# A change to a kernel

A Trainium2 kernel in raw Bass. Each change is traced through the code before it is run; then its result is given, and at the end why.

## The inputs

From the reference program:

~~~python
D_MODEL = 1024
BATCH = 1
SEQ = 256
DEPTH = 2
N_MIXERS = 2
N_RG_LAYERS = (DEPTH + 1) // 2
N_NSA_LAYERS = DEPTH // 2
RMS_EPS = 1e-6
D_FF = 4 * D_MODEL
D_RNN = D_MODEL
RG_BLOCKS = 4
RG_BLOCK_W = D_RNN // RG_BLOCKS
CONV_W = 4
RG_C = 8.0
N_HEADS = 16
HEAD_DIM = D_MODEL // N_HEADS
N_KV_GROUPS = 4
HEADS_PER_GROUP = N_HEADS // N_KV_GROUPS
CMP_LEN = 32
CMP_STRIDE = 16
CMP_RATIO = CMP_LEN // CMP_STRIDE
SLC_LEN = 64
N_SELECT = 16
WINDOW = 512
Q_BLOCK = 128
Q_COLS = N_HEADS * HEAD_DIM
KV_COLS = N_KV_GROUPS * HEAD_DIM
GATE_COLS = 3 * N_HEADS
NSA_IN_COLS = Q_COLS + 6 * KV_COLS + GATE_COLS
ALIBI_MAX = 8.0
NEG_INF = -1e30
FORCE_BONUS = 1e4
CHUNK = 64
N_A = DEPTH // 2
N_B = DEPTH - N_A
ALPHA = (2.0 * DEPTH) ** 0.25
BETA = (8.0 * DEPTH) ** -0.25
A_HEAD_DIM = 64
A_HEADS = D_MODEL // A_HEAD_DIM
LORA_W = 64
LORA_A = 64
LORA_G = 128
GN_EPS = 64e-5
B_HEAD_DIM = 64
B_HEADS = D_MODEL // (2 * B_HEAD_DIM)
SUBLN_EPS = 1e-5
REL_BUCKETS = 32
REL_MAX_DIST = 128
def setup_inputs(seed=0):
    out = dict(first_inputs(seed))
    for name, value in second_inputs(seed + 1).items():
        if name != "x":
            out[name + "_2"] = value
    return out
def setup_inputs(seed=0):
    import zlib
    import numpy as np
    out = dict(_drawn_inputs(seed))
    spreads = {}
    factors = {'norm_mix': 4.052,
     'norm_final': 2.861,
     'rg_b_a': 8.0,
     'rg_b_x': 8.0,
     'nsa_b_gate': 51.377,
     'nsa_pe_k': 60.474,
     'nsa_pe_v': 39.862,
     'a_w1_2': 5.345,
     'a_w2_2': 5.247,
     'a_a0_2': 6.697,
     'a_lnx_g_2': 16.612,
     'a_lnx_b_2': 44.118,
     'b_lam_2': 3.976,
     'b_subln_g_2': 5.523,
     'norm_ffn': 3.864}
    for name, (base, spread) in spreads.items():
        noise = np.random.default_rng([zlib.crc32(name.encode()), seed]).standard_normal(out[name].shape)
        drawn = base * np.exp(spread * noise) if base else spread * noise
        out[name] = __import__('jax').numpy.asarray(drawn.astype(out[name].dtype))
    for name, factor in factors.items():
        out[name] = (out[name] * factor).astype(out[name].dtype)
    return out
~~~

## The kernel

This version passes the check below. Parts that the changes do not touch are left out, as marked.

~~~python
import math
from contextlib import ExitStack
import concourse.bass as bass
import numpy as np
from concourse import mybir
P = 128
D = 1024
T = 256
NC = D // P
FF = 4 * D
TILE = 4096
RING = 3
RMS_EPS = 1e-6
LN_EPS = 1e-5
GN_EPS = 64e-5
# ... lines 16 to 20 left out
DH = 64
CMP_LEN, CMP_STRIDE = 32, 16
NCMP = T // CMP_STRIDE - 1
CH = 64
NT = T // CH
# ... lines 26 to 29 left out
NORMS = 9
# ... lines 31 to 67 left out
TURN, BANK, USE = {}, [], []
def _turns(name, n, first=None):
    TURN[name] = len(BANK)
# ... lines 71 to 115 left out
for _n, _w in [("w_k", 4), ("w_h", 1), ("a_h", 1), ("g_h", 1), ("w_z", 4), ("a_z", 4), ("kk", 1), ("g_z", 4), ("kk_b", 4),
               ("w_r", 4), ("w_v", 4), ("bonus", 4), ("vt", 4), ("gram_b", 8), ("gram_l", 4), ("bt", 4),
               ("gram_k", 8), ("kt", 4)]:
# ... lines 119 to 122 left out
for _t in range(NT):
    _turns(("wkv", _t), 4 if _t < NT - 1 else 3)
for _n, _w in [("gn_m", 4), ("gn_v", 1), ("gn_b", 4)]:
# ... lines 126 to 128 left out
for _n, _w in [("da_v", 4), ("da_q", 4), ("da_k", 4), ("bias", 6)]:
# ... lines 130 to 149 left out
def build(nc, weights, params, consts, rows, heads, t5, x_in, out):
# ... lines 151 to 157 left out
    with ctx:
        def sb(name, shape, dt=f32):
            return ctx.enter_context(nc.sbuf_tensor(name, shape, dt))
# ... lines 161 to 163 left out
        work = sb("work", [P, 17, NC * T])
        x = sb("x", [P, 2, D])
# ... lines 166 to 169 left out
        nst = sb("nst", [P, 20 * 2 * NORMS])
        zeros = sb("zeros", [P, P], bf16)
        def over(name, i, shape):
            return nc.alloc_sbuf_tensor_at(name, shape, f32r, offset=work_at + 4 * NC * T * i)
        psum = ctx.enter_context(nc.psum_tensor("psum", [P, 8, 512], f32))
# ... lines 175 to 180 left out
        spread_at = (con_at + 4 * (T + 2 * 2 * 8 * NCMP + 2 - D)) // 32 * 32
        spread = nc.alloc_sbuf_tensor_at("spread", [16, D], f32, offset=spread_at)
# ... lines 183 to 210 left out
        SM_NLAM, SM_GSUB, SM_LAM, SM_BGATE, SM_SP = 560, 562, 564, 566, 568
        SM_HALF_A, SM_HALF_X = 624, 632
# ... lines 213 to 219 stand in the diff
        def units(i):
            return work[:, i, :].rearrange("p (c n t) -> p c n t", c=NC, n=NT)
        rw_y = units(RW_Y)
        rw_ar = work[:, 4:6, :].rearrange("p a f -> p (a f)").rearrange("p (c n a t) -> p c n a t", c=NC, n=NT, a=2)
        rw_gk = work[:, 2:4, :].rearrange("p a f -> p (a f)").rearrange("p (c n t) -> p c n t", c=NC, n=NT)
        rw_gb = work[:, 8:10, :].rearrange("p a f -> p (a f)").rearrange("p (c n t) -> p c n t", c=NC, n=NT)
        rw_s = work[:, RW_X, 0:512].rearrange("p (c i) -> p c i", c=NC)
        rw_g = work[:, RW_X, 512:1024].rearrange("p (c i) -> p c i", c=NC)
        rw_u = work[:, RW_X, 1024:1536].rearrange("p (c i) -> p c i", c=NC)
        head_rstd = small[0:16, 0:T]
# ... lines 230 to 240 left out
        sems = {}
        def sig(name):
# ... lines 243 to 248 stand in the diff
        params_in = sig("params_in")
        x_loaded = [sig(f"x_loaded{th}") for th in range(2)]
# ... lines 251 to 263 left out
        def bank(q, n=512):
            return psum[:, BANK[q], 0:n]
        def bank2(q, a=2):
            return psum[:, BANK[q], :].rearrange("p (a t) -> p a t", a=a)
# ... lines 268 to 271 left out
        def read_out(eng, q):
            eng.wait_ge(bank_taken[BANK[q]], USE[q] + 1)
# ... lines 274 to 288 left out
        class Count:
            def __init__(self, eng):
                self.eng, self.n, self.last = eng, {}, None
            def done(self, ins, name):
                self.n[name] = self.n.get(name, 0) + 1
                self.last = name
                ins.then_inc(sig(name), 1)
            def taken(self, ins, q):
                self.last = f"bank_taken{BANK[q]}"
                self.n[self.last] = USE[q] + 1
                ins.then_inc(bank_taken[BANK[q]], 1)
            def settle(self):
                self.eng.wait_ge(sig(self.last), self.n[self.last])
        block = ctx.enter_context(nc.Block())
        @block.sync
        def _(sp):
# ... lines 305 to 309 left out
            sp.dma_start(scales[:, 0, :], bass.AP(rows.tensor, 0, [[0, P], [1, D]])).then_inc(sig("first_row_in"), 16)
# ... lines 311 to 329 left out
        def _(pe):
            mm = nc.tensor.matmul
            def open_bank(q):
                if USE[q]:
                    pe.wait_ge(bank_taken[BANK[q]], USE[q])
            def idle(q, n):
                for _ in range(n):
                    mm(bank(q), zeros[:, :], view(zeros[:, 0:1], [[0, 512]]), start=True, stop=True)
# ... lines 338 to 703 left out
            def lora_up(q, w, at, n, out_rows, src, ready):
                pe.wait_ge(sig("mixed"), 4 * ready)
                open_bank(q)
                for k in range(NC):
                    last = mm(psum[out_rows, BANK[q], 0:T], w[:, at + k * n:at + k * n + n], src[:, k, :],
                              start=(k == 0), stop=(k == NC - 1))
                last.then_inc(bank_filled, 1)
            def lora_down(q0, w, at, rows, hid, hid_turn):
                read_out(pe, hid_turn)
                for m in range(NC):
# ... lines 714 to 716 left out
                    last = mm(bank2(q)[:, m % 2, :], w[rows, at + m * P:at + m * P + P], hid,
# ... lines 718 to 728 left out
            def head_rows(q, src, ready, counts):
                open_bank(q)
                for c in range(NC):
                    if c % 2 == 0:
                        pe.wait_ge(sig(ready), counts[c // 2])
                    last = mm(psum[0:16, BANK[q], 0:T], cst("head")[:, 14 - 2 * c:30 - 2 * c], src[:, c, :],
                              start=(c == 0), stop=(c == NC - 1))
                last.then_inc(bank_filled, 1)
            def head_spread(q0):
                for c in range(NC):
# ... lines 739 to 741 left out
                    last = mm(bank2(q)[:, c % 2, :], spread[:, c * P:c * P + P], head_rstd, start=True, stop=True)
                    if c % 2:
                        last.then_inc(bank_filled, 1)
            def per_unit(q, c0, fn, width):
                open_bank(q)
                for c in range(c0, c0 + 512 // (NT * width)):
                    for tc in range(NT):
                        for hf in range(2):
                            at = ((c - c0) * NT + tc) * width
                            lhsT, rhs = fn(half(hf), c, tc)
                            last = mm(psum[half(hf), BANK[q], at:at + width], lhsT, rhs, start=True, stop=True)
# ... lines 753 to 766 left out
            lora_down(TURN["w_z"], w, 2048, slice(0, 64), lora_h[0:64, 0, :], TURN["w_h"])
            lora_down(TURN["a_z"], w, 2048, slice(64, 128), lora_h[64:128, 0, :], TURN["a_h"])
# ... lines 769 to 775 stand in the diff
                    pe.wait_ge(sig("r_split"), k // 2 + 1)
            def v_in(k):
# ... lines 778 to 797 left out
            for i in range(4):
                per_unit(TURN["bt"] + i, 2 * i, swap(chunks(RW_B)), CH)
            for c in range(NC):
                per_unit(TURN["gram_k"] + c, c, lambda hf, c, tc: (
                    chunks(RW_K)[hf, c, tc * CH:tc * CH + CH],
                    rw_ar[hf, c, tc, :, :].rearrange("p a t -> p (a t)")), 2 * CH)
            for i in range(4):
                per_unit(TURN["kt"] + i, 2 * i, swap(chunks(RW_K)), CH)
            for l in range(1, LEVELS):
                pe.wait_ge(sig("inv_masked"), l)
                for i in range(4):
# ... lines 809 to 811 left out
                    else:
                        pe.wait_ge(sig("inv_first"), 2)
                    per_unit(TURN[("inv_t", l)] + i, 2 * i, lambda hf, c, tc: (
                        units(RW_LM)[hf, c, tc, :], units(RW_X)[hf, c, tc, :]), CH)
                for i in range(4):
                    read_out(pe, TURN[("inv_t", l)] + i)
                    if l < LEVELS - 1:
                        per_unit(TURN[("inv_xy", l)] + 2 * i, 2 * i, lambda hf, c, tc: (
                            rw_y[hf, c, tc, :], units(RW_T1)[hf, c, tc, :]), CH)
                        per_unit(TURN[("inv_xy", l)] + 2 * i + 1, 2 * i, lambda hf, c, tc: (
                            units(RW_T1)[hf, c, tc, :], rw_y[hf, c, tc, :]), CH)
                    else:
                        per_unit(TURN[("inv_xy", l)] + i, 2 * i, lambda hf, c, tc: (
                            units(RW_T1)[hf, c, tc, :], rw_y[hf, c, tc, :]), CH)
            for i in range(4):
                read_out(pe, TURN[("inv_xy", LEVELS - 1)] + i)
                read_out(pe, TURN["vt"] + i)
                read_out(pe, TURN["bt"] + i)
                read_out(pe, TURN["kt"] + i)
            for c in range(NC):
                read_out(pe, TURN["gram_k"] + c)
            for tc in range(NT):
                q = TURN[("wkv", tc)]
                def heads(q, terms, first=True, final=True):
                    if first:
                        open_bank(q)
                    for c in range(NC):
                        for i, term in enumerate(terms):
                            for hf in range(2):
                                lhsT, rhs = term(half(hf), c)
                                last = mm(psum[half(hf), BANK[q], c * CH:c * CH + CH], lhsT, rhs,
# ... lines 843 to 846 left out
                state, y = q + 2, q + 3 if tc < NT - 1 else q + 2
                heads(q, [lambda hf, c: (rw_gk[hf, c, tc, 0:CH], units(RW_VT)[hf, c, tc, :])], True, tc == 0)
                heads(y, [lambda hf, c: (units(RW_VT)[hf, c, tc, :], rw_gk[hf, c, tc, CH:2 * CH])], True, False)
# ... lines 850 to 855 left out
                if tc < NT - 1:
                    heads(state, [lambda hf, c: (units(RW_KT)[hf, c, tc, :], units(RW_VT)[hf, c, tc, :])], True, False)
                read_out(pe, q + 1)
                if tc < NT - 1:
                    heads(state, [lambda hf, c: (units(RW_BT)[hf, c, tc, :], rw_u[hf, c, :])], False, True)
                heads(y, [lambda hf, c: (rw_u[hf, c, :], rw_gb[hf, c, tc, CH:2 * CH])], False, True)
            read_out(pe, TURN[("wkv", NT - 1)] + 2)
            head_sums(TURN["gn_m"], buf(RW_YO))
            head_rows(TURN["gn_v"], chunks(RW_TMP2), "gn_sq", [1, 2, 3, 4])
            open_bank(TURN["gn_b"])
            idle(TURN["gn_b"], 8)
            pe.wait_ge(sig("gn_rstd"), 1)
# ... lines 868 to 881 left out
            for i in range(6):
                q = TURN["bias"] + i
# ... lines 884 to 932 left out
        def _(act):
# ... lines 934 to 936 left out
            def filled(q):
                act.wait_ge(bank_filled, q + 1)
# ... lines 939 to 949 left out
            def stat(i, th, at=0):
                at += 20 * (2 * i + th)
                return nst[:, at:at + 1]
            def square(i, th, n):
                if i:
                    read_out(act, ACC[i][(th, n)])
                else:
                    act.wait_ge(x_loaded[th], 16)
# ... lines 958 to 965 stand in the diff
                done(A(act_split[:, 4 * n:4 * n + 4, 0, P * th:P * th + P], bank2(q, 4), ACT.Copy), "acts_high")
            def norm(i, next_tile=None):
                def out(th):
                    for n in range(2):
                        if i == 4:
                            q = TR[4][(th, n)]
                            filled(q)
                            taken(A(chunks(RW_X8)[:, 4 * n:4 * n + 4, P * th:P * th + P], bank2(q, 4), ACT.Copy), q)
# ... lines 974 to 1005 left out
            def mlp(layer, next_tile):
# ... lines 1007 to 1010 left out
                def first_high(th):
                    q = TURN[("up", layer, 0)] + 1 + 2 * th
                    filled(q)
                    done(A(up_split[:, :, 0, P * th:P * th + P], bank2(q, 4), ACT.Copy), "first_high")
# ... lines 1015 to 1031 left out
                    elif next_tile:
                        split(next_tile)
            def values_high(dst, src, i, ready, name):
# ... lines 1035 to 1041 stand in the diff
            act.wait_ge(params_in, 16)
            act.wait_ge(sig("conv_padded"), 1)
            def conv_in(i):
                q = TURN[f"rg_x{i // 2}"] + i % 2
                filled(q)
                A(rg_xp[:, 2 * i:2 * i + 2, 3:3 + T], bank2(q), ACT.Copy)
                for m in range(2):
                    c = 2 * i + m
                    ins = A(chunks(RG_XC)[:, c, :], bank2(q)[:, m, :], ACT.Identity, scale=col("conv_w", 24 + c),
                            bias=col("conv_b", c))
# ... lines 1052 to 1061 left out
            taken(A(tv_rows[0:8, :], psum[0:8, BANK[q], 0:384], ACT.Copy), q)
# ... lines 1063 to 1070 left out
            def output_branch(i):
                q = TURN[("rg_y", i)]
                filled(q)
                taken(A(chunks(RG_Y)[:, 2 * i:2 * i + 2, :], bank2(q), ACT.Copy), q)
            def gates_in(i):
                for blk in (2 * i, 2 * i + 1):
                    for g, (dst, bias) in enumerate(((RG_R, "b_a"), (RG_I, "b_x"))):
                        q = TURN[("rg_gates", i)] + 2 * (blk % 2) + g
                        filled(q)
                        for m in range(2):
                            c = 2 * blk + m
                            ins = A(chunks(dst)[:, c, :], bank2(q)[:, m, :], ACT.Tanh, scale=0.5,
                                    bias=small[:, (SM_HALF_A if g == 0 else SM_HALF_X) + c:][:, 0:1])
                        taken(ins, q)
            def decay(i):
                a, x2, u = (buf(b)[:, 1024 * i:1024 * i + 1024] for b in (RG_A, RG_R, RG_U))
                act.wait_ge(sig("rg_rate"), i + 1)
                done(A(a, x2, ACT.Exp, scale=-1.0), "rg_decay")
# ... lines 1089 to 1099 left out
            for i in range(2):
                act.wait_ge(sig("rg_sq"), i + 1)
                u = buf(RG_U)[:, i * 1024:i * 1024 + 1024]
                done(A(u, u, ACT.Sqrt, scale=0.25), "rg_root")
# ... lines 1104 to 1108 left out
            taken(A(chunks(RG_Y)[:, 2:4, :], bank2(q), ACT.Gelu_apprx_tanh), q)
            values_high(xc_split, xc_raw, 0, "hy_raw", "hy_high")
            values_high(xc_split, xc_raw, 1, "hy_raw", "hy_high")
            for i in (2, 3):
                q = TURN[("rg_y", i)]
                filled(q)
                taken(A(chunks(RG_Y)[:, 2 * i:2 * i + 2, :], bank2(q), ACT.Gelu_apprx_tanh), q)
# ... lines 1116 to 1121 stand in the diff
            norm(2)
            split("nsa_c")
            w_gate = col("w_gate", 0, 8 * 48)
# ... lines 1125 to 1130 left out
            for kv in range(2):
                q = TURN["c_in"] + kv
                filled(q)
                taken(A(c_in[:, kv, :, :], bank2(q), ACT.Copy), q)
            q = TURN["lam"]
            filled(q)
            taken(A(small[:, SM_LAM:SM_LAM + 2], bank(q, 2), ACT.Exp, scale=float(D)), q)
            split("nsa_q1")
            def queries(i):
                q = TURN["q"] + i
                filled(q)
                taken(A(chunks(NSA_Q)[:, 2 * i:2 * i + 2, :], bank2(q), ACT.Copy, scale=DH ** -0.5), q)
# ... lines 1143 to 1150 left out
            taken(A(c_hid[:, 1, :], bank(q)[:, 32:32 + 2 * NCMP], ACT.Gelu_apprx_tanh), q)
            q = TURN["gate"]
            filled(q)
# ... lines 1154 to 1159 stand in the diff
            act.wait_ge(sig("c_logits"), 1)
            done(A(c_s, c_s, ACT.Exp), "c_exp")
            q = TURN["k"] + 1
            filled(q)
            taken(A(nsa_k[:, 1, :, :], bank2(q), ACT.Copy), q)
            for j in range(12):
# ... lines 1166 to 1169 left out
                if j < 8:
                    for th in range(2):
                        for u in (2 * j, 2 * j + 1):
                            read_out(act, TURN[("score", j)] + 2 * th + u % 2)
                            for br in range(2):
                                s = nsa_s[:, u % 6, th, br, 0:P * (th + 1)]
                                at = (u % 6) * 4 + th * 2 + br
                                ins = A(s, s, ACT.Exp, scale=-1.0, bias=small[:, SM_MAX + at:SM_MAX + at + 1],
# ... lines 1178 to 1192 left out
            mlp(1, None)
            norm(4)
            for i in range(4):
# ... lines 1196 to 1201 stand in the diff
            q = TURN["a_h"]
            filled(q)
            taken(A(lora_h[64:128, 0, :], psum[64:128, BANK[q], 0:T], ACT.Copy), q)
# ... lines 1205 to 1211 left out
            def sigmoids(name, dst, bias):
                for c in range(NC):
                    q = TURN[name] + c // 2
                    filled(q)
                    ins = A(chunks(dst)[:, c, :], bank2(q)[:, c % 2, :], ACT.Sigmoid, bias=col(bias, c))
                    if c % 2:
                        taken(ins, q)
            sigmoids("w_z", RW_SIG, "w0")
# ... lines 1220 to 1228 stand in the diff
                filled(q)
                taken(A(chunks(RW_G)[:, 2 * i:2 * i + 2, :], bank2(q), ACT.Copy), q)
            for i in range(4):
# ... lines 1232 to 1234 left out
            done(A(buf(RW_P), buf(RW_LC), ACT.Exp, scale=-KAPPA), "decay_p")
            act.wait_ge(sig("log_decay"), 2)
            done(A(buf(RW_SIG), buf(RW_SIG), ACT.Exp, scale=-KAPPA), "decay_prev")
            done(A(buf(RW_LC), buf(RW_LC), ACT.Exp, scale=KAPPA), "decay_inv")
            def receptance(i):
                q = TURN["w_r"] + i
                filled(q)
                taken(A(chunks(RW_R)[:, 2 * i:2 * i + 2, :], bank2(q), ACT.Copy), q)
# ... lines 1243 to 1249 left out
            for i in range(4):
                q = TURN["w_v"] + i
                taken(A(chunks(RW_V)[:, 2 * i:2 * i + 2, :], bank2(q), ACT.Copy), q)
            act.wait_ge(sig("decayed"), 4)
            for name, dst in (("vt", RW_VT), ("bt", RW_BT), ("kt", RW_KT)):
# ... lines 1255 to 1258 left out
            for l in range(1, LEVELS):
                for i in range(4):
                    q = TURN[("inv_t", l)] + i
                    filled(q)
                    taken(A(buf(RW_T1)[:, i * 512:i * 512 + 512], bank(q), ACT.Copy), q)
                if l < 5:
                    split("rw_o0", [l - 1])
            for tc in range(NT):
# ... lines 1267 to 1271 left out
                y = q + 3 if tc < NT - 1 else q + 2
                filled(y)
                taken(A(chunks(RW_YO)[:, :, tc * CH:tc * CH + CH],
                       bank(y).rearrange("p (c i) -> p c i", c=NC), ACT.Copy), y)
            for i in range(4):
# ... lines 1277 to 1284 stand in the diff
            norm(5, "up2_0")
            mlp(2, "da_v0")
            norm(6)
            split("da_v1")
            def feature_major(name, dst, i, scale=1.0):
                q = TURN[name] + i
                filled(q)
                taken(A(chunks(dst)[:, 2 * i:2 * i + 2, :], bank2(q), ACT.Copy, scale=scale), q)
# ... lines 1293 to 1298 left out
            feature_major("da_q", DA_Q, 0, DH ** -0.5)
            feature_major("da_q", DA_Q, 1, DH ** -0.5)
            split("da_k0")
            feature_major("da_q", DA_Q, 2, DH ** -0.5)
            feature_major("da_q", DA_Q, 3, DH ** -0.5)
# ... lines 1304 to 1309 left out
            for u in range(14):
                if u < 8:
                    for sub in range(2):
                        act.wait_ge(sig("da_logits"), 2 * u + sub + 1)
                        for th in range(2):
                            s = da_s[:, u % 4, sub, P * th:P + T * th]
                            at = (u % 4) * 4 + sub * 2 + th
                            ins = A(s, s, ACT.Exp, bias=small[:, SM_MAX + at:SM_MAX + at + 1],
# ... lines 1318 to 1335 left out
                if u >= 7 and u % 2 == 1:
                    i = (u - 7) // 2
                    act.wait_ge(sig("da_recip"), i + 1)
                    done(A(da_rstd[:, i % 2, :], da_rstd[:, i % 2, :], ACT.Sqrt), "da_rstd")
                if u >= 8 and u % 2 == 0:
                    values_high(act_split, act_raw, (u - 8) // 2, "o_raw", "o_high")
            values_high(act_split, act_raw, 3, "o_raw", "o_high")
            split("da_o1")
            norm(7, "up3_0")
            mlp(3, None)
            norm(8)
        @block.vector
        def _(dve):
# ... lines 1349 to 1351 left out
            def filled(q):
                dve.wait_ge(bank_filled, q + 1)
            def step(ins):
                done(ins, "vector_step")
# ... lines 1356 to 1362 left out
            def stat(i, th, at, n=1):
                at += 20 * (2 * i + th)
                return nst[:, at:at + n]
            def add_in(i, th, n):
                q = ACC[i][(th, n)]
                filled(q)
                if i < 5:
                    taken(V.tensor_tensor(xt(th, n), xt(th, n), bank(q), ALU.add), q)
                else:
                    taken(V.scalar_tensor_tensor(xt(th, n), xt(th, n), ALPHA, bank(q), ALU.mult, ALU.add), q)
# ... lines 1373 to 1389 stand in the diff
                                                    scales[:, 0, 512 * n:512 * n + 512], ALU.subtract, ALU.mult))
            def apply(i, th):
                dve.wait_ge(sig("norm_rstd"), 2 * i + th + 1)
                for n in range(2):
                    f = slice(512 * n, 512 * n + 512)
                    if i < 5:
                        dst = xt(th, n) if i == 4 else buf(XN)[:, D * th + 512 * n:D * th + 512 * n + 512]
                        ins = V.scalar_tensor_tensor(dst, xt(th, n), stat(i, th, 15), scales[:, 0, f],
                                                     ALU.mult, ALU.mult)
                    else:
                        settle()
                        ins = V.scalar_tensor_tensor(xt(th, n), xt(th, n), stat(i, th, 15), scales[:, 1, f],
                                                     ALU.mult, ALU.add)
                    done(ins, "out_ready" if i == 8 else "normed")
            def acts_low(i, th, n):
# ... lines 1405 to 1407 left out
                taken(V.tensor_tensor(act_split[:, c, 1, t], bank2(q, 4), act_split[:, c, 0, t].bitcast(f32),
# ... lines 1409 to 1445 left out
            def mlp(layer, next_tile):
# ... lines 1447 to 1450 left out
                def first_low(th):
# ... lines 1452 to 1454 left out
                    taken(V.tensor_tensor(up_split[:, :, 1, t], bank2(q, 4), up_split[:, :, 0, t].bitcast(f32),
# ... lines 1456 to 1478 left out
            def values_low(dst, src, i, ready, name):
                dve.wait_ge(sig(ready), i + 1)
# ... lines 1481 to 1486 stand in the diff
            sp, s1, s2, s4 = (small[:, SM_SP + 8 * i:SM_SP + 8 * i + 8] for i in (0, 3, 4, 6))
            step(V.tensor_scalar(s4, col("lam", 0, 8), -1.0, None, ALU.mult))
# ... lines 1489 to 1491 left out
            step(V.tensor_scalar(s1, sp, 2.0, None, ALU.add))
            settle()
            step(V.reciprocal(s2, s1))
# ... lines 1495 to 1501 left out
            def conv(i):
                read_out(dve, TURN[f"rg_x{i // 2}"] + i % 2)
                for j in (2, 1, 0):
                    if j < 2:
                        settle()
                    for c in (2 * i, 2 * i + 1):
                        xc = chunks(RG_XC)[:, c, :]
                        ins = V.scalar_tensor_tensor(xc, rg_xp[:, c, j:j + T], col("conv_w", 8 * j + c), xc,
                                                     ALU.mult, ALU.add)
# ... lines 1511 to 1529 left out
            def rate(i):
# ... lines 1531 to 1533 left out
                done(V.scalar_tensor_tensor(r4, r4, 1.0, view(small[:, SM_SP + 8 + 4 * i:], [[1, 4], [0, T]]),
                                            ALU.add, ALU.mult), "rg_rate")
            def gated_input(i):
# ... lines 1537 to 1539 left out
                step(V.scalar_tensor_tensor(buf(RG_I)[:, s], buf(RG_I)[:, s], 1.0, buf(RG_XC)[:, s],
                                            ALU.add, ALU.mult))
            def decay_square(i):
                s = slice(i * 1024, i * 1024 + 1024)
                dve.wait_ge(sig("rg_a2"), i + 1)
                done(V.scalar_tensor_tensor(buf(RG_U)[:, s], buf(RG_R)[:, s], 1.0, buf(RG_U)[:, s],
                                            ALU.add, ALU.mult), "rg_sq")
# ... lines 1547 to 1554 left out
            for i in range(2):
# ... lines 1556 to 1559 left out
                for c in range(4 * i, 4 * i + 4):
                    ins = V.tensor_tensor_scan(chunks(RG_H)[:, c, :], chunks(RG_A)[:, c, :], chunks(RG_U)[:, c, :],
                                               0.0, ALU.mult, ALU.add)
# ... lines 1563 to 1643 left out
            def factors(j):
# ... lines 1645 to 1647 left out
                step(V.reciprocal(sums, sums))
# ... lines 1649 to 1652 left out
            def compressed_logits():
                for hf in range(2):
# ... lines 1655 to 1657 left out
                    taken(V.tensor_tensor(s, bank(q, 256).rearrange("p (a n) -> p a n", n=16)[:, :, 0:NCMP],
                                          cst("cmp_bias").rearrange("p (h a n) -> p h a n", h=2, n=NCMP)[:, hf, :, :],
                                          ALU.add), q)
# ... lines 1661 to 1664 left out
            def compressed_probs():
                dve.wait_ge(sig("c_exp"), 1)
                step(V.tensor_reduce(csum, c_s, AX.X, ALU.add))
                settle()
                step(V.reciprocal(csum, csum))
# ... lines 1670 to 1713 left out
            def mix(i, dst, name):
                for c in range(NC):
                    ins = V.scalar_tensor_tensor(dst(c), chunks(RW_XX)[:, c, :], col("mu", 8 * i + c),
                                                 chunks(RW_X8)[:, c, :], ALU.mult, ALU.add)
# ... lines 1718 to 1734 left out
            for i in range(4):
                read_out(dve, TURN["w_z"] + i)
                for c in (2 * i, 2 * i + 1):
                    ins = V.tensor_tensor_scan(chunks(RW_LC)[:, c, :], cst("seg"), chunks(RW_SIG)[:, c, :], 0.0,
                                               ALU.mult, ALU.add)
# ... lines 1740 to 1751 stand in the diff
                kk = buf(RW_KK)[:, 512 * i:512 * i + 512]
                filled(q)
                taken(V.tensor_tensor(kk, kk, bank(q), ALU.mult), q)
# ... lines 1755 to 1758 left out
            for c in range(NC):
                ins = V.tensor_scalar(chunks(RW_TMP)[:, c, :], chunks(RW_B)[:, c, :], -1.0, col("k_a", c),
                                      ALU.add, ALU.mult)
            step(ins)
            settle()
            step(V.scalar_tensor_tensor(buf(RW_K), buf(RW_TMP), 1.0, buf(RW_K), ALU.add, ALU.mult))
# ... lines 1765 to 1769 left out
            def units_of(i):
                return work[:, i, :].rearrange("p (u t) -> p u t", t=CH)
# ... lines 1772 to 1781 left out
            done(V.scalar_tensor_tensor(ar[:, :, 0, :], units_of(RW_KK), -1.0, units_of(RW_SIG), ALU.mult, ALU.mult),
                 "decayed")
            dve.wait_ge(sig("decay_p"), 1)
            done(V.tensor_tensor(ar[:, :, 1, :], units_of(RW_R), units_of(RW_P), ALU.mult), "decayed")
# ... lines 1786 to 1792 left out
            for i in range(4):
# ... lines 1794 to 1796 left out
                taken(V.scalar_tensor_tensor(buf(RW_V)[:, s], bank(q), float(DH), buf(RW_V)[:, s],
                                             ALU.mult, ALU.mult), q)
            gram_mask = view(cst("gram_mask"), [[0, NT], [1, 2 * CH]])
            for c in range(NC):
                q = TURN["gram_b"] + c
                filled(q)
                taken(V.tensor_tensor(rw_gb[:, c, :, :], bank2(q, NT), gram_mask, ALU.mult), q)
            for i in range(4):
                q = TURN["gram_l"] + i
# ... lines 1806 to 1815 stand in the diff
            for c in range(NC):
# ... lines 1817 to 1827 stand in the diff
                    x8 = units_of(RW_X)[:, 8 * i:8 * i + 8, :]
                    y8 = y_u[:, 8 * i:8 * i + 8, :]
                    if both:
                        q = TURN[("inv_xy", l)] + 2 * i
                        filled(q + 1)
                        taken(V.tensor_tensor(x8, x8, bank2(q, 8), ALU.add), q)
# ... lines 1834 to 1837 left out
                    taken(V.tensor_tensor(y8, y8, bank2(q, 8), ALU.add), q)
                if both:
                    split("rw_o0", [l - 1])
            for tc in range(NT):
                if tc < NT - 1:
# ... lines 1843 to 1845 left out
                    if tc:
                        taken(V.tensor_tensor(s, s, bank(q), ALU.add), q)
# ... lines 1848 to 1850 left out
                    done(V.tensor_tensor(rw_s, rw_s, view(rw_pc[:, :, tc:tc + 1], [[NT, NC], [0, CH]]), ALU.mult),
                         "state_next")
                    settle()
                for c in (2 * tc, 2 * tc + 1):
                    v, g = chunks(RW_V)[:, c, :], chunks(RW_G)[:, c, :]
                    read_out(dve, TURN["g_z"] + c // 2)
                    step(V.scalar_tensor_tensor(v, v, col("lnx_b", c), g, ALU.add, ALU.mult))
# ... lines 1858 to 1863 left out
                taken(V.tensor_tensor(y, y, bank(q), ALU.subtract), q)
            for i in range(4):
# ... lines 1866 to 1876 stand in the diff
                filled(q)
                y = chunks(RW_YO)[:, c, :]
                taken(V.tensor_tensor(y, y, bank2(q), ALU.mult), q)
                settle()
                done(V.tensor_tensor(act_raw[:, c, 1, :], y, chunks(RW_V)[:, c, :], ALU.add), "y_raw")
            gn_out(0)
            for i in range(4):
                if i < 3:
                    gn_out(i + 1)
                values_low(act_split, act_raw, i, "y_high", "y_split")
# ... lines 1887 to 1892 left out
            for i in range(6):
                q = TURN["bias"] + i
# ... lines 1895 to 1901 left out
            for u in range(15):
                if u < 8:
                    if u >= 4:
                        filled(TURN[("dpT", u - 4)])
                    for sub in range(2):
# ... lines 1907 to 1909 left out
                        taken(V.tensor_tensor(s, bank(q, 384), da_bias[:, u, :], ALU.add), q)
# ... lines 1911 to 1917 left out
                if 1 <= u <= 8:
# ... lines 1919 to 1921 left out
                    step(V.reciprocal(small[:, at:at + 4], small[:, at:at + 4]))
# ... lines 1923 to 1929 left out
                    for th in range(2):
                        s = da_s[:, v % 4, 0, P * th:P + T * th]
                        ins = V.scalar_tensor_tensor(s, da_s[:, v % 4, 1, P * th:P + T * th],
                                                     small[:, at + 2 + th:at + 3 + th], s, ALU.mult, ALU.add)
                    done(ins, "da_mixed")
                if 6 <= u <= 12 and u % 2 == 0:
# ... lines 1936 to 1939 left out
                    taken(V.tensor_scalar(r, bank(q), float(D // P), SUBLN_EPS, ALU.mult, ALU.add), q)
                    settle()
                    done(V.reciprocal(r, r), "da_recip")
# ... lines 1943 to 1956 left out
        def _(pool):
            def load_rows(i):
                at, n = ROW_AT[i], 1 if i < 5 else 2
                pool.dma_start(scales[:, 0:n, :].rearrange("p r d -> p (r d)"),
                               bass.AP(rows.tensor, at * D, [[0, P], [1, n * D]])).then_inc(sig("rows_in"), 16)
# ... lines 1962 to 1967 left out
            def step(ins):
                done(ins, "pool_step")
                settle()
# ... lines 1971 to 1973 left out
            step(G.tensor_scalar(s3, s2, 1.0 / 17, 1.0 / 15, ALU.mult, ALU.add))
            for k in (13, 11, 9, 7, 5, 3, 1):
                step(G.tensor_tensor(s3, s3, s2, ALU.mult))
                step(G.tensor_scalar(s3, s3, 1.0 / k, None, ALU.add))
# ... lines 1978 to 1980 left out
            done(G.tensor_tensor(sp_up, s3, s4, ALU.add), "sp_done")
# ... lines 1982 to 2000 left out
                                            ALU.mult).then_inc(sig("probs_scaled"), 1)
            next_rows(4)
# ... lines 2003 to 2010 stand in the diff
                m = cst("inv_mask")[:, l * CH:l * CH + CH]
                nc.gpsimd.tensor_tensor(lm, gb_u[:, :, 0, :], view(m, [[0, 32], [1, CH]]),
                                        ALU.mult).then_inc(sig("inv_masked"), 1)
            pool.wait_ge(bank_filled, TURN[("wkv", NT - 2)] + 4)
# ... lines 2015 to 2024 left out
def _down(w):
    return [w[i * 512:i * 512 + 512].reshape(4, P, D).transpose(1, 0, 2).reshape(P, TILE)
# ... lines 2027 to 2031 left out
def _pad(a, w):
    out = np.zeros((P, w), np.float32)
# ... lines 2034 to 2037 left out
def _consts():
# ... lines 2039 to 2044 left out
    bias = np.zeros((P, 2, 2, 8, NCMP))
    for hf in range(2):
        for th in range(2):
            for j in range(8):
                dd = p + P * th - (n * CMP_STRIDE + CMP_LEN - 1)[None, :]
                bias[:, hf, th, j] = np.where(dd >= 0, -slope((2 * (j // 4) + hf) * 4 + j % 4) * dd, -MASKED)
    c["cmp_bias"] = bias.reshape(P, -1)
    c["cmp_valid"] = np.concatenate([p >= CMP_LEN - 1, p + P >= CMP_LEN - 1], 1)
    c["ident"] = np.eye(P)
    c["mean_d"] = np.full((P, P), 1.0 / D)
    c["mean_head"] = np.kron(np.eye(2), np.full((DH, DH), 1.0 / DH))
    c["head"] = np.where(np.arange(30)[None, :] - 14 == p // DH, 1.0, 0.0)
    c["seg"] = np.broadcast_to(np.arange(T) % CH != 0, (P, T))
    s, t = (p % CH), np.arange(CH)[None, :]
    c["gram_mask"] = np.concatenate([s < t, s <= t], 1)
# ... lines 2060 to 2063 left out
    c["flip"] = np.eye(P)[::-1]
# ... lines 2065 to 2071 left out
def _weights(i):
    t = []
    w = i["rg_w_in"][0]
    t += _tiles(w[:, D:])
    y0, y1 = _tiles(w[:, :D])
# ... lines 2077 to 2080 left out
    order = np.concatenate([np.arange(h * DH, h * DH + DH) for h in _head_order()])
    kv = [w[:, D + b * 256:D + b * 256 + 256] for b in range(6)]
    t += _tiles(np.concatenate([kv[3], kv[5]], 1))
    t += _tiles(np.concatenate([kv[0], kv[1]], 1))
    w1 = np.stack([i["nsa_w1_k"][0], i["nsa_w1_v"][0]]).reshape(2, CMP_LEN, DH, DH)
    w1 = w1.transpose(2, 0, 1, 3).reshape(DH, TILE)
    t += _tiles(w[:, :D][:, order])
# ... lines 2088 to 2096 left out
    t += _tiles(i["b_w_kv_2"][:, D:]) + _tiles(i["b_w_q_2"][0]) + _tiles(i["b_w_kv_2"][:, :D])
# ... lines 2098 to 2100 left out
def _params(i):
# ... lines 2102 to 2104 left out
    v["w_gate"] = i["nsa_w_in"][0][:, D + 6 * 256:][:, cols].reshape(8, P, 48).transpose(1, 0, 2).reshape(P, -1)
# ... lines 2106 to 2139 left out
~~~

## The check

Each version is built for the chip and then run in the instruction-level simulator with its race detector on. The run must end, and the outputs must be finite and agree with the reference within bounds. A version can fail by a data race, a semaphore race, a deadlock, NaN or inf, wrong values, a read of memory that it has not written, or a refusal by the build. The simulator fills memory that was never written with NaN and refuses most reads of bytes that still belong to an earlier tile.

## Change 1, to the kernel above

~~~diff
--- before.py
+++ after.py
@@ -213,7 +213,7 @@
         RW_MIX_K, RW_MIX_W, RW_MIX_A, RW_MIX_G = 4, 5, 6, 7
         RW_X8, RW_XX, RW_K, RW_KK, RW_SIG, RW_B, RW_G, RW_R, RW_TMP = 8, 9, 10, 11, 12, 13, 14, 15, 16
         RW_V, RW_VT, RW_P, RW_LC = 6, 7, 8, 9
-        RW_X, RW_BT, RW_T1, RW_KT, RW_LM, RW_Y = 11, 12, 15, 16, 10, 13
+        RW_X, RW_BT, RW_T1, RW_KT, RW_LM, RW_Y = 11, 12, 10, 16, 15, 13
         RW_YO, RW_TMP2 = 10, 15
         v_split = over("v_split", 6, [P, NC, 2, T])
         v_raw = work[:, 6:8, :].rearrange("p a f -> p (a f)").rearrange("p (c s t) -> p c s t", c=NC, s=2)
@@ -243,6 +243,7 @@
             if name not in sems:
                 sems[name] = ctx.enter_context(nc.semaphore(name))
             return sems[name]
+        ln_eps, gn_eps = nst[:, 18:19], nst[:, 38:39]
         slot_full = [sig(f"slot_full{i}") for i in range(RING)]
         bank_filled = sig("bank_filled")
         bank_taken = [sig(f"bank_taken{i}") for i in range(8)]
@@ -769,7 +770,7 @@
             head_rows(TURN["kk"], chunks(RW_TMP), "kk_sq", [1, 1, 2, 2])
             lora_down(TURN["g_z"], w, 3072, slice(0, 128), lora_h[:, 1, :], TURN["g_h"])
             pe.wait_ge(sig("spread_in"), 16)
-            pe.wait_ge(sig("kk_recip"), 1)
+            pe.wait_ge(sig("kk_rstd"), 1)
             head_spread(TURN["kk_b"])
             def r_in(k):
                 if k % 2 == 0:
@@ -958,8 +959,13 @@
                 at = D * th + 512 * n
                 done(A(buf(JUNK)[:, at:at + 512], xt(th, n), ACT.Square, accum_out=stat(i, th, n)), "norm_sq")
             def root(i, th):
-                act.wait_ge(sig("norm_recip"), 2 * i + th + 1)
-                done(A(stat(i, th, 15), stat(i, th, 15), ACT.Sqrt, scale=float(D) if i < 5 else 1.0), "norm_rstd")
+                act.wait_ge(sig("norm_var"), 2 * i + th + 1)
+                if i < 5:
+                    done(A(stat(i, th, 15), stat(i, th, 14), ACT.Ln, scale=1.0 / D), "norm_log")
+                else:
+                    done(A(stat(i, th, 15), stat(i, th, 13), ACT.Ln, bias=ln_eps), "norm_log")
+                settle()
+                done(A(stat(i, th, 15), stat(i, th, 15), ACT.Exp, scale=-0.5), "norm_rstd")
             def acts_high(i, th, n):
                 q = TR[i][(th, n)]
                 filled(q)
@@ -1035,7 +1041,7 @@
                 act.wait_ge(sig(ready), i + 1)
                 done(A(dst[:, 2 * i:2 * i + 2, 0, :], src[:, 2 * i:2 * i + 2, 1, :], ACT.Copy), name)
             act.wait_ge(sig("zeroed"), 1)
-            A(stat(0, 0, 19), zeros[:, 0:1], ACT.Sqrt)
+            act.preload_act_table_set("natural_log_exp_and_others")
             norm(0, "rg_x0")
             act.wait_ge(sig("sp_abs"), 1)
             done(A(small[:, SM_SP:SM_SP + 8], small[:, SM_SP:SM_SP + 8], ACT.Exp, scale=-1.0), "sp_exp")
@@ -1116,6 +1122,7 @@
             split("rg_o0", [2, 3])
             values_high(xc_split, xc_raw, 2, "hy_raw", "hy_high")
             values_high(xc_split, xc_raw, 3, "hy_raw", "hy_high")
+            act.preload_act_table_set("natural_log_exp_and_others")
             split("rg_o1")
             norm(1, "up0_0")
             mlp(0, "nsa_v")
@@ -1154,6 +1161,7 @@
             act.wait_ge(sig("gate_bias"), 1)
             taken(A(gate_rows, psum[0:48, BANK[q], 0:T], ACT.Tanh, scale=0.5,
                     bias=small[0:48, SM_BGATE:SM_BGATE + 1]), q)
+            act.preload_act_table_set("natural_log_exp_and_others")
             q = TURN["k"]
             filled(q)
             taken(A(nsa_k[:, 0, :, :], bank2(q), ACT.Copy), q)
@@ -1196,6 +1204,7 @@
                 q = TURN["w_k"] + i
                 filled(q)
                 taken(A(chunks(RW_K)[:, 2 * i:2 * i + 2, :], bank2(q), ACT.Copy), q)
+            act.preload_act_table_set("sigmoid_and_others")
             q = TURN["w_h"]
             filled(q)
             taken(A(lora_h[0:64, 0, :], psum[0:64, BANK[q], 0:T], ACT.Tanh), q)
@@ -1220,9 +1229,11 @@
             for i in range(4):
                 values_high(act_split, act_raw, i, "r_raw", "r_high")
             sigmoids("a_z", RW_B, "a0")
-            q = TURN["kk"]
-            filled(q)
-            taken(A(head_rstd, psum[0:16, BANK[q], 0:T], ACT.Sqrt), q)
+            act.preload_act_table_set("natural_log_exp_and_others")
+            read_out(act, TURN["kk"])
+            done(A(head_rstd, head_rstd, ACT.Ln), "kk_log")
+            settle()
+            done(A(head_rstd, head_rstd, ACT.Exp, scale=-0.5), "kk_rstd")
             split("rw_r0")
             for i in range(4):
                 q = TURN["g_z"] + i
@@ -1277,8 +1288,11 @@
                 s = slice(i * 512, i * 512 + 512)
                 read_out(act, TURN["gn_m"] + i)
                 done(A(buf(RW_TMP2)[:, s], buf(RW_YO)[:, s], ACT.Square), "gn_sq")
-            act.wait_ge(sig("gn_recip"), 1)
-            done(A(head_rstd, head_rstd, ACT.Sqrt), "gn_rstd")
+            q = TURN["gn_v"]
+            filled(q)
+            taken(A(head_rstd, psum[0:16, BANK[q], 0:T], ACT.Ln, scale=1.0 / DH, bias=gn_eps[0:16, :]), q)
+            settle()
+            done(A(head_rstd, head_rstd, ACT.Exp, scale=-0.5), "gn_rstd")
             for i in range(4):
                 values_high(act_split, act_raw, i, "y_raw", "y_high")
             split("rw_o1")
@@ -1373,17 +1387,16 @@
                     settle()
                     step(V.bn_stats(stat(i, th, 6 * n, 6), xt(th, n)))
             def stats(i, th):
-                v, r = stat(i, th, 14), stat(i, th, 15)
+                v = stat(i, th, 14)
                 if i < 5:
                     dve.wait_ge(sig("norm_sq"), 4 * i + (4 if th else 2 if i % 2 == 0 else 3))
-                    step(V.scalar_tensor_tensor(v, stat(i, th, 0), D * RMS_EPS, stat(i, th, 1), ALU.add, ALU.add))
+                    done(V.scalar_tensor_tensor(v, stat(i, th, 0), D * RMS_EPS, stat(i, th, 1), ALU.add, ALU.add),
+                         "norm_var")
                 else:
                     settle()
-                    step(V.bn_aggr(stat(i, th, 12, 2), stat(i, th, 0, 12).rearrange("p (a b) -> p a b", a=2)))
+                    done(V.bn_aggr(stat(i, th, 12, 2), stat(i, th, 0, 12).rearrange("p (a b) -> p a b", a=2)),
+                         "norm_var")
                     settle()
-                    step(V.tensor_scalar(v, stat(i, th, 13), LN_EPS, None, ALU.add))
-                settle()
-                done(V.reciprocal(r, v), "norm_recip")
                 if i >= 5:
                     for n in range(2):
                         step(V.scalar_tensor_tensor(xt(th, n), xt(th, n), stat(i, th, 12),
@@ -1481,6 +1494,8 @@
                 c = slice(2 * i, 2 * i + 2)
                 done(V.tensor_tensor(dst[:, c, 1, :], src[:, c, 1, :], dst[:, c, 0, :].bitcast(f32), ALU.subtract), name)
             done(V.memset(zeros[:, :], 0.0), "zeroed")
+            step(V.memset(ln_eps, LN_EPS))
+            step(V.memset(gn_eps, GN_EPS))
             done(V.memset(rg_xp[:, :, 0:3], 0.0), "conv_padded")
             norm(0, "rg_x0")
             dve.wait_ge(params_in, 16)
@@ -1740,12 +1755,11 @@
             done(ins, "log_decay")
             settle()
             done(V.tensor_tensor(buf(RW_SIG), buf(RW_LC), buf(RW_SIG), ALU.subtract), "log_decay")
+            q = TURN["kk"]
+            filled(q)
+            taken(V.tensor_scalar(head_rstd, psum[0:16, BANK[q], 0:T], 1e-24, None, ALU.max), q)
             for i in range(4):
                 values_low(act_split, act_raw, i, "r_high", "r_split")
-            read_out(dve, TURN["kk"])
-            step(V.tensor_scalar(head_rstd, head_rstd, 1e-12, None, ALU.max))
-            settle()
-            done(V.reciprocal(head_rstd, head_rstd), "kk_recip")
             split("rw_r0")
             for i in range(4):
                 q = TURN["kk_b"] + i
@@ -1806,10 +1820,6 @@
                 filled(q)
                 taken(V.tensor_tensor(units_of(RW_X)[:, 8 * i:8 * i + 8, :], bank2(q, 8),
                                       view(cst("inv_mask0"), [[0, 8], [1, CH]]), ALU.mult), q)
-            for c in range(NC):
-                q = TURN["gram_k"] + c
-                filled(q)
-                taken(V.tensor_tensor(rw_gk[:, c, :, :], bank2(q, NT), gram_mask, ALU.mult), q)
             y_u = units_of(RW_Y)
             gb_u = work[:, 8:10, :].rearrange("p a f -> p (a f)").rearrange("p (u a t) -> p u a t", a=2, t=CH)
             eye = view(cst("diag"), [[0, 32], [1, CH]])
@@ -1817,11 +1827,16 @@
                 read_out(dve, TURN["gram_b"] + c)
             for i in range(4):
                 read_out(dve, TURN["gram_l"] + i)
+            done(V.tensor_tensor(units_of(RW_X), units_of(RW_X), eye, ALU.add), "inv_first")
+            filled(TURN["bt"] + 3)
             step(V.tensor_tensor(y_u, gb_u[:, :, 0, :], view(cst("inv_mask"), [[0, 32], [1, CH]]), ALU.mult))
             settle()
-            done(V.tensor_tensor(units_of(RW_X), units_of(RW_X), eye, ALU.add), "inv_first")
             done(V.tensor_tensor(y_u, y_u, eye, ALU.add), "inv_first")
             settle()
+            for c in range(NC):
+                q = TURN["gram_k"] + c
+                filled(q)
+                taken(V.tensor_tensor(rw_gk[:, c, :, :], bank2(q, NT), gram_mask, ALU.mult), q)
             for l in range(1, LEVELS):
                 both = l < LEVELS - 1
                 for i in range(4):
@@ -1866,11 +1881,6 @@
                 y = buf(RW_YO)[:, 512 * i:512 * i + 512]
                 dve.wait_ge(sig("gn_sq"), i + 1)
                 step(V.tensor_tensor(y, y, buf(RW_G)[:, 512 * i:512 * i + 512], ALU.mult))
-            q = TURN["gn_v"]
-            filled(q)
-            taken(V.tensor_scalar(head_rstd, psum[0:16, BANK[q], 0:T], 1.0 / DH, GN_EPS, ALU.mult, ALU.add), q)
-            settle()
-            done(V.reciprocal(head_rstd, head_rstd), "gn_recip")
             def gn_out(i):
                 q = TURN["gn_b"] + i
                 c = slice(2 * i, 2 * i + 2)
@@ -2003,8 +2013,7 @@
             pool.dma_start(spread[:, :], heads).then_inc(sig("spread_in"), 16)
             gb_u = work[:, 8:10, :].rearrange("p a f -> p (a f)").rearrange("p (u a t) -> p u a t", a=2, t=CH)
             lm = work[:, RW_LM, :].rearrange("p (u t) -> p u t", t=CH)
-            pool.wait_ge(sig("inv_first"), 2)
-            pool.wait_ge(bank_filled, TURN["kt"] + 4)
+            pool.wait_ge(sig("inv_first"), 1)
             for l in range(1, LEVELS):
                 if l > 1:
                     pool.wait_ge(bank_filled, TURN[("inv_t", l - 1)] + 4)
~~~

### Trace

1. Hunks in order.
- RW_T1 goes from work buffer 15 to 10, RW_LM from 10 to 15.
- `ln_eps`, `gn_eps` are nst columns 18 and 38.
- PE waits `kk_rstd` instead of `kk_recip`.
- ACT `root`: waits `norm_var`, then Ln, settle, Exp in stat 15.
- ACT table preloads at five places; the Sqrt warm-up into stat 19 goes.
- ACT kk: waits with `read_out` for the kk bank to be taken, then Ln and Exp on `head_rstd`.
- ACT gn: takes gn_v with Ln, then Exp.
- DVE `stats`: eps add and reciprocal go; `norm_var` is signalled.
- DVE: two memsets of the eps columns.
- DVE kk: takes the kk bank with max 1e-24, before the r_split work.
- DVE gram_k evacuation moves after `inv_first`; `filled(TURN["bt"] + 3)` is added.
- DVE gn: the gn_v evacuation, its settle and the reciprocal go.
- Pool: waits `inv_first` 1 only.

2. Buffer swap, LM at 15. Buffer 15 held RW_R. Its printed DVE reader is `units_of(RW_R), units_of(RW_P)`, signalled as "decayed", and PE's gram_b turns use that product. DVE passes `read_out(dve, TURN["gram_b"] + c)` and gram_l before the first `inv_first`, so Pool's first LM write comes after that read. Pool reads rw_gb, whose eight writes the same read_outs settle. For l = 2 and up Pool waits bank_filled for `inv_t` l-1, so PE has finished with the old mask. RW_TMP2 (15) is written by ACT only after wkv. This closes on the printed waits.

3. T1 at 10. Buffer 10 held RW_K, which PE reads in gram_k and kt. ACT writes T1 after `filled` of the first inv_t turn. PE issues that after kt, and the Trainium skill states that matmuls complete in program order. RW_YO (10) is written by ACT after `filled(y)` of wkv, behind every inv_xy matmul. That lets Pool drop the kt wait.

4. y_u at 13 is RW_B. PE reads RW_B in gram_b and bt. The old gram_k `filled` covered this; the new `filled(TURN["bt"] + 3)` waits for the last bt group. Can delaying gram_k hang? DVE waits only on bt before taking gram_k, bt comes before gram_k on PE, and ACT takes bt. No printed cycle. `inv_first` still reaches 2 before PE's wait, and the last settle waits for 2, covering X and y before level 1.

5. Norms. For i < 5, v = s0 + s1 + D·eps, and exp(-0.5·ln(v/D)) equals the old sqrt(D/v). For i >= 5, ACT reads stat 13 plus 1e-5. Counts: the first norm gives `norm_var` 1 and 2; norm 8 gives 17 and 18, matching 2i+th+1. After bn_aggr the kept settle waits for `norm_var`, so the mean at stat 12 is complete before the subtract. ACT's settle on `norm_log` comes between Ln and Exp. Whether ACT binds `settle` stands in lines 934 to 936, left out; nothing printed contradicts it.

6. Eps columns. Slots span 20 columns and the printed uses end at 15, so 18 and 38 are free as far as shown. The memsets are vector_steps, and a later settle on vector_step (in the softplus block) counts them, long before ACT's norm 5. Sound.

7. kk. DVE: `filled(q)`, then `taken` with max 1e-24; ACT: `read_out(act, TURN["kk"])`, Ln, settle, Exp, then `kk_rstd` 1, awaited by PE before head_spread. The clamp keeps Ln finite, and sqrt then max 1e-12 is the same value. PE fills kk before g_z and before any r_split wait, so DVE waiting earlier closes no printed cycle.

8. gn on ACT. `filled(q)` then Ln with scale 1/DH and bias `gn_eps[0:16, :]`, both on partitions 0 to 15. `taken` sets last to the bank's semaphore, so settle waits for USE+1; then Exp signals gn_rstd. The numbers match the old ones.

9. gn on DVE: what went with the removed block? What remains is, for i = 0..3, `step(V.tensor_tensor(y, y, buf(RW_G)...` on columns 512i to 512i+512 of RW_YO, then `gn_out(0)`. That does `filled(q)`, then `taken(V.tensor_tensor(y, y, bank2(q), ALU.mult), q)` on `chunks(RW_YO)[:, 0:2, :]`, which is columns 0 to 512: exactly the bytes step i = 0 wrote. Previously the gn_v `taken` and its `settle()` stood between; that wait, on a later DVE instruction's completion, covered the four steps. Lines 1866 to 1876 are all in the diff, and `filled(q)` follows directly, so no hidden line restores a wait.

10. Does `filled(TURN["gn_b"])` order it by another route? Going back: gn_b matmuls wait `gn_rstd`; that is ACT's Exp, after Ln, after gn_v; gn_v waits `gn_sq` 1 to 4, which are ACT squares after `read_out(act, TURN["gn_m"] + i)`. The DVE end of the chain is the gn_m subtract, before the multiply by G. Nothing waits on the vector_step count of these four steps. Does DVE order suffice? The Trainium skill states that the Vector engine's drain does not make a same-engine read-after-write safe, and that a semaphore is the remedy in general. It also says one intervening DVE op removed the stale read in its measurement, and three steps intervene here. Yet the kernel does wait with ops in between: `read_out(dve, TURN["gram_b"] + c)` before reading bytes DVE wrote many ops earlier. A detector going by semaphores finds the write of step 0 and the read in gn_out(0) unordered.

11. The rest of gn_out: its own settle, on the bank's count for the multiply, lies behind all four steps, so gn_out(1) to gn_out(3) are covered. The hole is gn_out(0) alone, and it is there on every schedule.

12. Weighing: the swap, the norms and kk all close on printed waits. The remaining doubts, the preload call and ACT's settle name, rest on unseen lines. The certain fault is the unwaited read of RW_YO columns 0 to 512 after the gn_v settle was removed. The forecast is that the race detector reports a data race on DVE between the G multiply and the first gn_out multiply.

Verdict before the run: it fails with a data race (chance of passing: 10 in 100).

### Result

The version failed with a data race.

~~~text
RaceCondition: Single-core race (core 0)
READ(work) without proper synchronization with prior op WRITE(work) which is DVE instruction #851, but this READ is only synchronized with DVE instructions through #850.
Prior Instruction I-14153 : DVE TensorTensor wait:S[gn_sq]>=1 out=[dt.float32@work_set+20480:[[34816, 128], [1, 512]]] in=[dt.float32@work_set+20480:[[34816, 128], [1, 512]], dt.float32@work_set+28672:[[34816, 128], [1, 512]]] op=AluOpType.mult  update:S[vector_step]++1
Current Instruction I-14161 : DVE TensorTensor wait:S[bank_filled]>=355 out=[dt.float32@work_set+20480:[[34816, 128], [1, 512]]] in=[dt.float32@work_set+20480:[[34816, 128], [1, 512]], dt.float32@psum_set:[[4096, 128], [1, 512]]] op=AluOpType.mult  update:S[bank_taken0]++1
~~~

## Trying a fix

Steps 9 and 10 found this fault: I-14153, the G multiply of i = 0 and DVE instruction #851, is still unwaited when I-14161, the first multiply of `gn_out(0)`, reads the same 512 columns after waiting only for bank_filled. A repair can supply a DVE wait on vector_step after the four multiplies.

~~~diff
--- before.py
+++ after.py
@@ -1882,4 +1882,5 @@
                 dve.wait_ge(sig("gn_sq"), i + 1)
                 step(V.tensor_tensor(y, y, buf(RW_G)[:, 512 * i:512 * i + 512], ALU.mult))
+            settle()
             def gn_out(i):
                 q = TURN["gn_b"] + i
~~~

The last `done` before the new `settle()` is the fourth G multiply, so DVE waits for the full vector_step count, which covers all four writes before any `gn_out` reads them. No count changes and no cycle arises, since the wait is on DVE's own earlier work. The risk left is a second fault that this one hid, in the lines after gn or in the handling of the eps columns; the race appeared late in the kernel, so most of the change already ran. Chance of passing: 88 in 100.

The patched version passed the check.

The run confirms that the wait closes the reported race and that no later fault shows in the check; the patched version was not run on a chip. It proves no hunk alone. The patch cures the fault and keeps the whole change. It makes `gn_out(0)` wait for all four G multiplies, though its first multiply reads only what the first of them wrote. A wait for the count of that first one would do as well, since the settle inside `gn_out(0)` covers the other three, so the repair did not have to wait for all four. A `settle()` as first line of `gn_out` would also do.

## Why change 1 failed

The rule comes from the message and the Trainium skill's Vector engine page: a DVE read of DVE's own write needs a wait or an explicit drain, since program order does not count. Before the change, the `settle()` after the gn_v `taken` gave that wait.

On a chip, harm is unlikely (not run): the Trainium skill's Vector engine page says one intervening DVE op removed the stale read in its measurements. Three multiplies stand between here. It still advises a semaphore.

The trace in hindsight. The forecast of the trace was right, for the right cause. Steps 9 and 10 decided it: they found the wait that left with the removed block and followed the route back from gn_b to the gn_m subtract. Step 5 left ACT's `settle` to left-out lines, and step 12 left open the preload call and that name; both stand unchanged in the patched version, so the checked run accepts them. The buffer swap, the moved gram_k evacuation and the earlier Pool start also stand there unchanged and passed the check as part of the whole.

To carry over. When a block is moved from one engine to another, list the settles that leave with it and check whether a later instruction on the old engine relied on them for bytes that this engine wrote earlier.
